# A change to a kernel

A Trainium2 kernel in Tile. Each change is traced through the code before it is run; then its result is given, and at the end why.

## The inputs

From the reference program:

~~~python
D_MODEL = 2048
BATCH = 1
SEQ = 256
DEPTH = 1
GRID_W = 64
CTX_LEN = 256
D_MIX = D_MODEL
HG_WIDTH = D_MIX // 2
HG_HEADS = 8
HG_DK = HG_WIDTH // HG_HEADS
HG_DV = HG_WIDTH // HG_HEADS
HG_CHUNK = 64
RG_WIDTH = D_MIX - HG_WIDTH
RG_BLOCKS = 8
RG_BW = RG_WIDTH // RG_BLOCKS
RG_CONV = 4
RG_C = 8.0
FFN_CONV = 3
D_FF = 11 * D_MODEL // 4
N_PROJ = 5 * HG_WIDTH + 2 * RG_WIDTH
EPS = 1e-6
kernel_name = "hybrid_hgrn2_rglru_dit_trunk"
_first_inputs = setup_inputs
_narrow_inputs = setup_inputs
~~~

The reference program's inputs, by name, type and shape:

~~~text
x: float32 [1, 256, 2048]
c: float32 [1, 2048]
ctx: float32 [1, 256, 2048]
c_ctx: float32 [2048]
w_mod: float32 [1, 2048, 12288]
b_mod: float32 [1, 12288]
norm_g: float32 [1, 4, 2048]
w_in: float32 [1, 2048, 7168]
hg_lower_bounds: float32 [1, 2, 1024]
hg_norm_g: float32 [1, 1024]
rg_conv_w: float32 [1, 4, 1024]
rg_conv_b: float32 [1, 1024]
rg_wa: float32 [1, 2, 8, 128, 128]
rg_ba: float32 [1, 2, 1024]
rg_wx: float32 [1, 2, 8, 128, 128]
rg_bx: float32 [1, 2, 1024]
rg_lambda: float32 [1, 2, 1024]
w_out: float32 [1, 2048, 2048]
ffn_w_up: float32 [1, 2048, 11264]
ffn_conv_w: float32 [1, 3, 11264]
ffn_conv_b: float32 [1, 11264]
ffn_w_down: float32 [1, 5632, 2048]
~~~

## The kernel

This version passes the check below. Parts that the changes do not touch are left out, as marked.

~~~python
from contextlib import ExitStack
import numpy as np
import concourse.bass as bass
import concourse.tile as tile
from concourse import mybir
from concourse._compat import with_exitstack
F32 = mybir.dt.float32
F32R = mybir.dt.float32r
U8 = mybir.dt.uint8
AF = mybir.ActivationFunctionType
OP = mybir.AluOpType
PSUM = bass.MemoryType.PSUM
D = 2048
KC = D // 128
T = 256
NH = 8
DFF = 11 * D // 4
NJ = DFF // 128
GW = 64
GR = T // GW
EPS = 1e-6
_SM = {}
# ... lines 23 to 27 left out
SMALL = _off
EARLY = [("rx", 0), ("rx", 1), ("rx", 2), ("zf", 0), ("zb", 0), ("v", 0)]
ORDER = [("q", 0), ("zf", 1), ("zb", 1), ("rx", 3), ("v", 1), ("q", 1),
# ... lines 31 to 37 left out
BASE = {"q": 0, "zf": 8, "zb": 16, "v": 24, "g": 32, "rx": 40, "rg": 48}
# ... lines 39 to 57 left out
):
    nc = tc.nc
    ctx.enter_context(tc.manual_schedule())
    pe, act, dve, pool = nc.tensor, nc.scalar, nc.vector, nc.gpsimd
    def sub(t, off, dims):
        return bass.AP(tensor=t.tensor, offset=t.offset + off, ap=[list(t.ap[0])] + dims)
    cp = ctx.enter_context(tc.tile_pool(name="cp", bufs=1))
    wp = ctx.enter_context(tc.tile_pool(name="wp", bufs=1))
    mp = ctx.enter_context(tc.tile_pool(name="mp", bufs=2))
    psm = ctx.enter_context(tc.tile_pool(name="psm", bufs=3, space=PSUM))
    psl = ctx.enter_context(tc.tile_pool(name="psl", bufs=2, space=PSUM))
    pss = ctx.enter_context(tc.tile_pool(name="pss", bufs=1, space=PSUM))
    psx = ctx.enter_context(tc.tile_pool(name="psx", bufs=1, space=PSUM))
    def mbank():
        return psm.tile([128, 512], F32, name="mb", tag="mb")
    def lbank():
        return psl.tile([128, 512], F32, name="lv", tag="lv")
    turn = {"s": 0}
    def sbank(which=None):
        if which is None:
            which = turn["s"] = 1 - turn["s"]
        return pss.tile([128, 512], F32, name="sd", tag=f"sd{which}")
    def xbank():
        return psx.tile([128, 512], F32, name="xb", tag="xb")
    sm = cp.tile([128, SMALL], F32, name="sm")
    nc.sync.dma_start(sm, small)
    def P(name, k=0, n=1):
        o = _SM[name] + k
        return sm[:, o:o + n]
    ident = cp.tile([128, 128], F32, name="ident")
    masks = cp.tile([128, 7, 128], U8, name="masks")
    sel = cp.tile([4, 2], F32, name="sel")
    ones = cp.tile([128, 1], F32, name="ones")
    dve.memset(ones, 1.0)
    entries = []
    gens = []
    halves = []
    fetched, ring = {}, {}
    state = {"next": 0, "split": 0, "fetch": 0}
    H = 1024
    LATER = object()
    BACK = ("rg_all", "mod2_all", "mod2_sum", "norms", "mix_gen", "transposes", "gate2", "second_norm", "gate_rows",
            "first_norm")
    RING = 3
    DEPTH = 4
    LEAD = 2
    def add_entry(**e):
        e["half0"] = len(halves)
        e["nh"] = e.get("nh", 2)
        halves.extend((len(entries), h) for h in range(e["nh"]))
        entries.append(e)
    def fetch(upto=None):
        while state["fetch"] < (upto or len(entries)):
            j = state["fetch"]
            if j >= RING:
                e = entries[j - RING]
                if state["next"] <= j - RING if e["nh"] == 0 else state["split"] < e["half0"] + e["nh"]:
                    return
            fetched[j] = wp.tile([128, D], F32, name="wf", tag="wf", bufs=RING)
            n = entries[j]["nh"] * H or D
            nc.sync.dma_start(fetched[j][:, :n], entries[j]["src"])
            state["fetch"] += 1
    def split_to(k, lo=dve):
        while state["split"] <= min(k, len(halves) - 1):
            j, h = halves[state["split"]]
            if j not in fetched or (entries[state["next"]]["nh"] == 0 and j > state["next"] + 1):
                return
            wh = wp.tile([128, H], F32R, name="wh", tag="wh", bufs=DEPTH)
            wl = wp.tile([128, H], F32R, name="wl", tag="wl", bufs=DEPTH)
            w = fetched[j][:, h * H:(h + 1) * H]
            if entries[j].get("hi") == "dve":
                dve.tensor_copy(wh, w)
            else:
                act.activation(wh, w, AF.Copy)
            lo.tensor_tensor(wl, w, wh.bitcast(F32), op=OP.subtract)
            ring[state["split"]] = (wh, wl)
            state["split"] += 1
            fetch()
    def step(which=None):
        later = []
        for g in which or list(gens):
            try:
                if next(g) is LATER:
                    later.append(g)
            except StopIteration:
                gens.remove(g)
        for g in later:
            try:
                next(g)
            except StopIteration:
                gens.remove(g)
    def alive(*names):
        return [g for g in gens if g.__name__ in names]
    def drain():
        while gens:
            step()
    def run(upto):
        while state["next"] < upto:
            i = state["next"]
            e = entries[i]
            for name in e.get("after", ()):
                while alive(name):
                    step(alive(name))
            for c in range(e["nt"]):
                split_to(e["half0"] + c * e["nh"] // e["nt"] + LEAD)
                if "pre" in e:
                    e["pre"](c)
                step()
                e["mm"](c, (lambda h: ring[e["half0"] + h]) if e["nh"] else fetched[i])
            if e.get("done"):
                e["done"]()
            state["next"] += 1
            fetch()
    def run_group(n):
        i = state["next"]
        ps = [entries[i + b]["view"]() for b in range(n)]
        for kc in range(KC):
            for b in range(n):
                k = entries[i + b]["half0"]
                entries[i + b]["mmk"](ps[b], kc, lambda h: ring[k + h], kc)
        for b in range(n):
            entries[i + b]["done"]()
        state["next"] += n
    def tasks_after(gen):
        gens.insert(sum(g.__name__ not in BACK for g in gens), gen)
    def add_s1(src, h, n, after, view=None, hi="act", order=range(KC)):
        box = {}
        nt = n // 128
        per = KC // nt
        def start():
            box["ps"] = mbank()[:, :n] if view is None else view()
            return box["ps"]
        def mmk(ps, kc, get, i):
            wh, wl = get(kc // 8)
            w = slice(kc % 8 * 128, (kc % 8 + 1) * 128)
            hh, hl = h["hh"][:, kc, :n], h["hl"][:, kc, :n]
            pe.matmul(ps, wh[:, w], hh, start=(i == 0), stop=False)
            pe.matmul(ps, wh[:, w], hl, start=False, stop=False)
            pe.matmul(ps, wl[:, w], hh, start=False, stop=(i == KC - 1))
        def mm(c, get):
            if c == 0:
                start()
            for i in range(c * per, (c + 1) * per):
                mmk(box["ps"], order[i], get, i)
        def done():
            g = after(box["ps"])
            if g is not None:
                tasks_after(g)
        add_entry(src=src, nt=nt, mm=mm, mmk=mmk, view=start, done=done, hi=hi)
    pre = ExitStack()
    hp = tc.tile_pool(name="hp", bufs=1, side="right")
    hpool = hp.__enter__()
    h1 = {"hh": hpool.tile([128, KC, 512], F32R, name="hh"), "hl": hpool.tile([128, KC, 512], F32R, name="hl")}
    lp_ = tc.tile_pool(name="oyp", bufs=1)
    oyp = lp_.__enter__()
    oy = oyp.tile([128, KC, T], F32, name="oy")
    ot, yt = oy[:, :NH, :], oy[:, NH:, :]
    tp = pre.enter_context(tc.tile_pool(name="tp", bufs=1))
    xt = [oy.rearrange("p (k a) t -> p k (a t)", a=2), tp.tile([128, KC // 2, 512], F32, name="xt")]
    def xk(kc, n=1):
        h, k = divmod(kc, KC // 2)
        return xt[h][:, k:k + n, :] if n > 1 else xt[h][:, k, :]
    mod1 = {}
    def add_mod1(g, q, after, whole):
        rows = 2 if whole else 4
        def mm(c, get):
            if q == 0:
                mod1["ps"] = sbank(g // 4)
            ps = mod1["ps"][0:rows, :]
            for k in range(4):
                if whole:
                    pe.matmul(ps, cs[:, :, 4 * q + k], get[:, k * 512:(k + 1) * 512],
                              start=(q == 0 and k == 0), stop=(q == 3 and k == 3))
                    continue
                wh, wl = get(k // 2)
                cc = c4[:, 4 * q + k, :]
                s = slice(k % 2 * 512, (k % 2 + 1) * 512)
                pe.matmul(ps, cc, wh[:, s], start=(q == 0 and k == 0), stop=False)
                pe.matmul(ps, cc, wl[:, s], start=False, stop=(q == 3 and k == 3))
        def done():
            if q == 3:
                tasks_after(after(mod1["ps"], sel if rows == 4 else ident[0:2, 0:2]))
        add_entry(src=wmod[g, q], nt=1, nh=0 if whole else 2, mm=mm, done=done)
    s1 = cp.tile([128, 2, KC], F32, name="s1")
    sh1 = cp.tile([128, 2, KC], F32, name="sh1")
    def mod1_sums(ps, sel):
        n = sel.shape[0]
        sb = tp.tile([4, 512], F32, name="msb", tag="msb", bufs=2)[0:n, :]
        act.activation(sb, ps[0:n, :], AF.Copy)
        yield
        if n == 4:
            yield
        for j in range(4):
            pe.matmul(ps[:, 2 * j:2 * j + 2], sb[:, j * 128:(j + 1) * 128], sel, start=True, stop=True)
        yield
        return ps[:, 0:8].rearrange("p (j w) -> p w j", w=2)
    def mod1_shift(g):
        def gen(ps, sel):
            v = yield from mod1_sums(ps, sel)
            b = P("bm", 4 * g, 4)[:, None, :].to_broadcast([128, 2, 4])
            dve.tensor_tensor(sh1[:, :, 4 * g:4 * g + 4], v, b, op=OP.add)
        return gen
    def mod1_scale(g):
        def h1_gen(ps, sel):
# ... lines 262 to 267 left out
            if g:
                yield
            while not xdone:
                yield
            for kc in range(4 * g, 4 * g + 4):
                f = tp.tile([128, 512], F32, name="hf", tag="hf", bufs=2)
                for w in range(2):
                    t = slice(w * 256, (w + 1) * 256)
                    act.activation(h1["hh"][:, kc, t], xk(kc)[:, t], AF.Identity,
                                   bias=sh1[:, w, kc:kc + 1], scale=s1[:, w, kc:kc + 1])
                    (pool if 0 < g < 3 else dve).tensor_scalar(
                        f[:, t], xk(kc)[:, t], s1[:, w, kc:kc + 1], sh1[:, w, kc:kc + 1], op0=OP.mult, op1=OP.add)
                dve.tensor_tensor(h1["hl"][:, kc, :], f, h1["hh"][:, kc, :].bitcast(F32), op=OP.subtract)
                if kc % 2:
                    yield
# ... lines 283 to 285 left out
    def add_early(g, third):
        def mm(c, get):
            wh, wl = get(0)
            b = 2 * third + c
            if g == 0:
                early[b] = (mbank, mbank, mbank, lbank, lbank, xbank)[b]()
            for k in range(4):
                kc = 4 * g + k
                w = slice(c * 512 + k * 128, c * 512 + (k + 1) * 128)
                pe.matmul(early[b], wh[:, w], h1["hh"][:, kc, :], start=(kc == 0), stop=False)
                pe.matmul(early[b], wh[:, w], h1["hl"][:, kc, :], start=False, stop=False)
                pe.matmul(early[b], wl[:, w], h1["hh"][:, kc, :], start=False, stop=(kc == KC - 1))
        def done():
            if g == 3:
                for b in range(2 * third, 2 * third + 2):
                    name, i = EARLY[b]
                    tasks_after(rx_raw(i, early[b]) if name == "rx" else raw(name, early[b]))
        add_entry(src=wearly[g, third], nt=2, nh=1, mm=mm, done=done, after=("h1_gen",))
    due = iter((15, 17, 19, 23, 25, 27, 29, 31, 32, 32, 32, 32))
    todo = [(g, third) for g in range(4) for third in range(3)]
    n = next(due)
    for i in range(32):
        g, q = divmod(i, 4)
        g, kind = divmod(g, 2)
        add_mod1(4 * kind + g, q, (mod1_shift, mod1_scale)[kind](g), i < 16)
        while todo and n == i + 1:
            add_early(*todo.pop(0))
            n = next(due, None)
    n_start = len(entries)
    afters = {
        "rx": lambda b, ps: rx_raw(b, ps), "rg": lambda b, ps: rgate_gen(b, ps), "zf": lambda h, ps: z_gen(h, 0, ps),
        "zb": lambda h, ps: z_gen(h, 1, ps), "v": lambda h, ps: v_gen(h, ps), "q": lambda h, ps: q_gen(h, ps),
        "g": lambda h, ps: g_gen(h, ps)}
    for i, (name, b) in enumerate(ORDER):
        add_s1(win[i], h1, 512 if name in ("rx", "zf", "zb", "v") else 256,
               lambda ps, name=name, b=b: afters[name](b, ps), hi="dve" if name == "rg" else "act")
    n_close = len(entries) - 2
    n_g = len(entries)
    mix = {}
    last = [0, 1, 2, 3, 4, 5, 8, 9, 10, 11, 12, 13, 14, 15, 6, 7]
    for n in range(KC):
        add_s1(wout[n], mix, 256, lambda ps, n=n: out_gen(n, ps), order=last if n == 0 else range(KC))
    n_out = len(entries)
    h2 = {}
    upbox = {}
    def up_view(j, half):
        def f():
            upbox[j, half] = (mbank, lbank)[half]()[:, :T + 2]
            return upbox[j, half]
        return f
    for j in range(NJ):
        add_s1(wup[j], h2, T + 2, lambda ps: None, view=up_view(j, 0))
        add_s1(wup[NJ + j], h2, T + 2, lambda ps, j=j: up_gen(j), view=up_view(j, 1))
    n_up = len(entries)
    dn = {}
    def down_mm(half, kc, tb, wh, wl, ns=(0, 1)):
        ah, al = dn[half * NJ + kc]
        t = slice(tb * 128, (tb + 1) * 128)
        for a, w, first, last in ((ah, wh, True, False), (ah, wl, False, False), (al, wh, False, True)):
            for n in ns:
                s = slice(n * 512, (n + 1) * 512)
                pe.matmul(dn["ps" + str(half)][tb * 2 + n], a[:, t], w[:, s],
                          start=(kc == 0 and first), stop=(kc == NJ - 1 and last))
    def add_down(half, u):
        def mm(c, get):
            kc = 2 * u + c
            if u == 0 and c == 0:
                dn["ps" + str(half)] = [lbank(), lbank(), sbank(), sbank()] if half == 0 else \
                    [xbank(), mbank(), mbank(), mbank()]
            last = u >= NJ // 2 - 2 and half == 1
            if not last:
                for tb in range(2):
                    down_mm(half, kc, tb, *get(c))
                dn.pop(half * NJ + kc)
            elif u == NJ // 2 - 2:
                dn["w", c] = get(c)
            else:
                for ns in (((0, 1),), ((0,), (1,)))[c]:
                    for k in range(4):
                        down_mm(half, NJ - 4 + k, c, *(dn["w", k] if k < 2 else get(k - 2)), ns)
                    for n in ns:
                        final(c, n)
        def pre(c):
            k = half * NJ + 2 * u + c + 2
            if k < 2 * NJ:
                act_split(k)
        def done():
            if u == NJ // 2 - 1:
                if half == 0:
                    tasks_after(down_gen())
        add_entry(src=wdn[half, u], nt=2, mm=mm, done=done, pre=pre)
    for half in range(2):
        for u in range(NJ // 2):
            add_down(half, u)
    nc.sync.dma_start(sel, sel_d)
    fetch()
    def load_x(q):
        nc.sync.dma_start(xk(4 * q, 4), xs[:, 4 * q:4 * q + 4, :])
    load_x(0)
    nc.sync.dma_start(ident, ident_d)
    mf32 = tp.tile([128, 7 * 128], F32, name="mf32")
    cs = cp.tile([128, 2, KC], F32, name="cs")
    c4 = cp.tile([128, KC, 4], F32R, name="c4")
    sg = tp.tile([128, 32], F32, name="csg")
# ... lines 390 to 395 left out
    lb = cp.tile([128, 2 * NH], F32, name="lb")
    oml = cp.tile([128, 2 * NH], F32, name="oml")
    sp4, sp8 = P("c", 0, 16), P("c", 16, 16)
    def gate_consts():
        ss_ = tp.tile([128, 16], F32, name="lbs")
        se = tp.tile([128, 16], F32, name="lbe")
        sr = tp.tile([128, 16], F32, name="lbr")
        la = tp.tile([128, 16], F32, name="la")
        lu = tp.tile([128, 16], F32, name="lu")
        lz = tp.tile([128, 16], F32, name="lz")
        lp = tp.tile([128, 16], F32, name="lp")
# ... lines 407 to 433 left out
    dummy = cp.tile([128, 1], F32, name="dummy")
    def sqrt_table():
        act.activation(dummy, ones, AF.Sqrt)
    def rsqrt(dst, src, scale, t1, t2):
        dve.tensor_scalar(t1, src, scale, EPS, op0=OP.mult, op1=OP.add)
        act.activation(t2, t1, AF.Sqrt)
        dve.reciprocal(dst, t2)
        dve.tensor_tensor(t2, dst, dst, op=OP.mult)
        dve.scalar_tensor_tensor(t2, t2, -0.5, t1, op0=OP.mult, op1=OP.mult)
        dve.scalar_tensor_tensor(dst, t2, 1.5, dst, op0=OP.add, op1=OP.mult)
    rq = cp.tile([128, 3, 16], F32, name="rq")
    def token_sums(sqs, nb, bank=sbank):
        ps = bank()
        for b in range(nb):
            for i, sq in enumerate(sqs):
                pe.matmul(ps[:, b:b + 1], sq[:, b * 128:(b + 1) * 128], ones,
                          start=(i == 0), stop=(i == len(sqs) - 1))
        return ps[:, :nb]
    def spread(cols, nb, bank=sbank):
        ps = bank()
        for b in range(nb):
            pe.matmul(ps[:, b * 128:(b + 1) * 128], cols[:, b:b + 1].to_broadcast([128, 128]), ident,
                      start=True, stop=True)
        return ps[:, :nb * 128]
    xdone = []
    def first_norm():
        qs = tp.tile([128, 2, 512], F32, name="qs0")
        for q in range(4):
            if q < 3:
                load_x(q + 1)
            for i in range(4 * q, 4 * q + 4, 2):
                sq = tp.tile([128, 2, 512], F32, name="sq", tag="sq", bufs=2)
# ... lines 466 to 482 left out
        rb0 = tp.tile([128, 512], F32, name="rb0")
        act.activation(rb0, pb, AF.Copy)
        for kc in range(KC):
# ... lines 486 to 490 left out
    def raw(name, ps):
        o = {"zf": 0, "zb": 512, "v": 1024}[name]
        act.activation(oyf[:, o:o + 512], ps, AF.Copy)
        raws[name] = oyf[:, o:o + 512]
        return
        yield
    fdone = set()
    def rx_raw(b, ps):
        if b < 7:
            o = {0: 8, 1: 6, 2: 14, 3: 12, 4: 6, 5: 14, 6: 6}[b] * T
            t = oyf[:, o:o + 512]
        else:
            while NH - 1 not in fdone:
                yield
            t = hq.tile([128, 2, 512], F32, name="f", tag="f", bufs=1)[:, 0, :]
        act.activation(raster(t[:, :T]), colmaj(ps[:, :T]), AF.Copy)
        act.activation(t[:, T:], ps[:, T:], AF.Copy)
        rgsrc[b] = t
    def raster(t):
        return t.rearrange("p (r w) -> p w r", r=GR)
    def colmaj(t):
        return t.rearrange("p (w r) -> p w r", r=GR)
# ... lines 513 to 517 left out
    gg1 = cp.tile([128, KC], F32, name="gg1")
    s2 = cp.tile([128, KC], F32, name="s2")
    sh2 = cp.tile([128, KC], F32, name="sh2")
    mod2 = {}
    def mod2_fetch(u):
        g, kc = divmod(u, KC)
        if 8 + g < 24 and u not in mod2:
            mod2[u] = mp.tile([128, 512], F32, name="wm", tag="wm", bufs=5)
            nc.sync.dma_start(mod2[u], wmod[8 + g, kc // 4][:, (kc % 4) * 512:(kc % 4 + 1) * 512])
    def mod2_acc(g, acc):
        for kc in range(KC):
            u = KC * g + kc
            for ahead in range(5):
                mod2_fetch(u + ahead)
            w = mod2.pop(u)
            cc = cs[:, 0, kc:kc + 1]
            if kc == 0:
                dve.tensor_scalar(acc, w, cc, None, op0=OP.mult)
            else:
                dve.scalar_tensor_tensor(acc, w, cc, acc, op0=OP.mult, op1=OP.add)
            yield
    def mod2_gen():
        for g in range(12):
            acc = mp.tile([128, 512], F32, name="macc", tag="macc", bufs=2)
            yield from mod2_acc(g, acc)
            gens.append(mod2_sum(g, acc))
# ... lines 544 to 547 left out
        ps = xbank()
# ... lines 549 to 574 left out
    ssq = cp.tile([128, 2 * NH], F32, name="ssq")
    hp2_cm = tc.tile_pool(name="hp2", bufs=1, side="right")
    hq = hp2_cm.__enter__()
    pc = hq.tile([128, 2, T], F32, name="pc")
    pool.memset(pc, 1.0)
    wgs = {}
    def wg_fetch(b):
        if b < NH:
            wgs[b] = hq.tile([128, 4, 128], F32, name="wg", tag="wg")
            nc.sync.dma_start(wgs[b], wgate[b])
    ydone = set()
    def rg_all():
        for b in range(NH):
            while b not in rgsrc:
                yield
            yield from rg_chain(b, rgsrc[b].rearrange("p (a t) -> p a t", a=2))
            ydone.add(b)
    def rg_chain(b, x):
        xh, xl, wh, wl = (hq.tile([128, 512], F32R, name=n, tag=n) for n in ("xh", "xl", "gh", "gl"))
        wg = wgs[b].rearrange("p a n -> p (a n)")
        act.activation(wh, wg, AF.Copy)
        pool.tensor_tensor(wl, wg, wh.bitcast(F32), op=OP.subtract)
        wg_fetch(b + 1)
        xc = hq.tile([128, 2, T], F32, name="xc", tag="xc")
# ... lines 599 to 609 left out
        for d in range(2):
            k = 8 * d + b
            r, iv, th, t = (hq.tile([128, 512], F32, name=n, tag=n) for n in ("r", "iv", "th", "t"))
# ... lines 613 to 641 left out
    def rgate_gen(b, ps):
        while b not in ydone:
            yield
        gl = cp.tile([128, T], F32, name="gl", tag="gl", bufs=1)
        act.activation(raster(gl), colmaj(ps), AF.Gelu_apprx_tanh)
        yield
        pool.tensor_tensor(yt[:, b, :], yt[:, b, :], gl, op=OP.mult)
# ... lines 649 to 652 left out
    def z_gen(h, d, ps):
        if d == 0:
            hd[h] = {"f": hq.tile([128, 2, 512], F32, name="f", tag="f", bufs=1) if h else
                     oyf[:, :1024].rearrange("p (a t) -> p a t", a=2),
                     "k": hq.tile([128, 2, 512], F32, name="k", tag="k", bufs=2)}
        f, k = hd[h]["f"], hd[h]["k"]
        act.activation(k[:, d, :], ps, AF.Sigmoid, scale=-1.0)
        act.activation(f[:, d, :], ps, AF.Sigmoid)
        yield
        o, l = oml[:, 8 * d + h:8 * d + h + 1], lb[:, 8 * d + h:8 * d + h + 1]
        dve.tensor_scalar(f[:, d, :], f[:, d, :], o, l, op0=OP.mult, op1=OP.add)
        dve.tensor_scalar(k[:, d, :], k[:, d, :], o, None, op0=OP.mult)
    def v_gen(h, ps):
        if h:
            vt = hq.tile([128, 512], F32, name="vt", tag="vt")
# ... lines 668 to 674 left out
        v = hq.tile([128, 4, 128], F32, name="v", tag="v", bufs=2)
# ... lines 676 to 680 left out
    def q_gen(h, ps):
        while h and h - 1 in hd:
            yield
        q = hq.tile([128, T], F32, name="q", tag="q")
        act.activation(q, ps, AF.Sigmoid)
        yield
        dve.tensor_tensor(q, q, ps, op=OP.mult)
        yield from tree(h, q)
    def tree(h, q):
        f, k, v = hd[h]["f"], hd[h]["k"], hd[h]["v"]
        qa = hq.tile([128, 2, T], F32, name="qa", tag="qa")
        ks = hq.tile([128, T], F32, name="ks", tag="kc", bufs=3)
        ad = hq.tile([128, 2, 128], F32, name="ad", tag="ad")
# ... lines 694 to 706 left out
        kc, qc = {}, {}
        def join(i):
            dve.copy_predicated(ad, masks[:, i:i + 1, :].to_broadcast([128, 2, 128]), levs.pop(i))
        levs = {}
        for i in range(10):
            hh = 1 << i
            n = T // (2 * hh)
            if 1 < i < 9:
# ... lines 715 to 717 left out
                for b in range(2):
                    s = slice(b * 128, (b + 1) * 128)
                    pe.matmul(bank[:, o + b * 128:o + (b + 1) * 128], kc[i - 2][:, s], qc[i - 2][:, s],
                              start=True, stop=True)
                levs[i - 2] = bank[:, o:o + T].rearrange("p (a b) -> p a b", a=2)
                if i == 2:
                    first = bank[:, 0:T]
            if i == 3:
                act.activation(ad.rearrange("p a b -> p (a b)"), first, AF.Copy)
            elif i % 2 and i > 3:
                join(i - 4)
                join(i - 3)
            if i < 7:
                kv = sub(k, 0, [[2 * hh, n], [512 + hh, 2], [1, hh]])
                qv = sub(qa, hh, [[2 * hh, n], [T - hh, 2], [1, hh]])
                kc[i] = hq.tile([128, T], F32, name="kc", tag="kc", bufs=3)
                qc[i] = hq.tile([128, T], F32, name="qc", tag="qc", bufs=3)
                for dst, src in ((kc[i], kv), (qc[i], sub(qa, T, [[2 * hh, n], [hh - T, 2], [1, hh]]))):
                    act.activation(dst.rearrange("p (n a i) -> p n a i", a=2, i=hh), src, AF.Copy)
                yield LATER
                if i == 3:
                    join(0)
                pool.tensor_tensor(kv, kv, sub(tt, 1, [[2, n], [ts - 1, 2], [0, hh]]), op=OP.mult)
                dve.tensor_tensor(qv, qv, sub(tt, 0, [[2, n], [ts + 1, 2], [0, hh]]), op=OP.mult)
                tn = hq.tile([128, 2, n], F32, name=f"tn{i}", tag=f"tn{i % 2}")
                dve.tensor_tensor(tn, sub(tt, 0, [[ts, 2], [2, n]]), sub(tt, 1, [[ts, 2], [2, n]]), op=OP.mult)
                tt, ts = tn, n
                fdone.add(h)
            if i == 9:
                lev2 = lbank()
                pe.matmul(lev2[:, 0:128], k[:, 0, 0:128], qa[:, 0, 128:T], start=True, stop=True)
                pe.matmul(lev2[:, 128:T], k[:, 1, 128:T], qa[:, 1, 0:128], start=True, stop=True)
            yield
        ax = q.rearrange("p (a b) -> p a b", a=2)
# ... lines 752 to 754 left out
        yield
        pcx = lbank()
        for s in range(2):
            for d in range(2):
                pe.matmul(pcx[:, s * T:(s + 1) * T], k[:, d, T + s * 128:T + (s + 1) * 128], qa[:, d, :],
                          start=(d == 0), stop=(d == 1))
        ac = qa
        act.activation(ac.rearrange("p a b -> p (a b)"), pcx, AF.Copy)
        yield
        po = lbank()[:, :T]
        for b in range(2):
            t = slice(b * 128, (b + 1) * 128)
            for i, (vi, m) in enumerate(((2, ac[:, 0, t]), (3, ac[:, 1, t]), (b, ad[:, b, :]), (1 - b, ax[:, 1 - b, :]))):
                pe.matmul(po[:, t], v[:, vi, :], m, start=(i == 0), stop=(i == 3))
        act.activation(ot[:, h, :], po, AF.Copy)
        sq = qa[:, 0, :]
        act.activation(sq, po, AF.Square)
        yield
        pq = lbank()
        for b in range(2):
            pe.matmul(pq[:, b:b + 1], sq[:, b * 128:(b + 1) * 128], ones, start=True, stop=True)
        dve.tensor_copy(ssq[:, 2 * h:2 * h + 2], pq[:, 0:2])
        del hd[h]
        hdone.add(h)
    def head_norm(h0, n):
        s = slice(2 * h0, 2 * (h0 + n))
        rsqrt(rso[:, s], ssq[:, s], 1.0 / 128, rq[:, 0, s], rq[:, 1, s])
    rso = cp.tile([128, 2 * NH], F32, name="rso")
    def g_gen(h, ps):
        sg = cp.tile([128, T], F32, name="gl", tag="gl", bufs=1)
        act.activation(sg, ps, AF.Silu)
        while h not in normed:
            yield
        dve.scalar_tensor_tensor(ot[:, h, :], ot[:, h, :], P("hg", h), sg, op0=OP.mult, op1=OP.mult)
        pb = spread(rso[:, 2 * h:2 * h + 2], 2)
        dve.tensor_tensor(ot[:, h, :], ot[:, h, :], pb, op=OP.mult)
    normed, hdone = set(), set()
    def norms():
        while NH - 2 not in hdone:
            yield
        yield
        head_norm(0, NH - 1)
        normed.update(range(NH - 1))
        while NH - 1 not in hdone:
            yield
        yield
        head_norm(NH - 1, 1)
        normed.add(NH - 1)
    gens.append(norms())
    run(n_close)
    while alive("q_gen", "norms", "rg_all", "rgate_gen", "rx_raw"):
        step()
    hp2_cm.__exit__(None, None, None)
    mix_cm = tc.tile_pool(name="mixp", bufs=1)
    mixp = mix_cm.__enter__()
    mix["hh"] = mixp.tile([128, KC, T], F32R, name="mh")
    mix["hl"] = mixp.tile([128, KC, T], F32R, name="ml")
    def mix_split(k):
        a, b = (raster, colmaj) if k < NH else ((lambda x: x), (lambda x: x))
        hi, lo, v = a(mix["hh"][:, k, :]), a(mix["hl"][:, k, :]), b(oy[:, k, :])
        act.activation(hi, v, AF.Copy)
        (pool if k % 3 == 1 else dve).tensor_tensor(lo, v, hi.bitcast(F32), op=OP.subtract)
    def mix_gen():
        for k in (0, 1, 2, 3, 4, 5, 8, 9, 10, 11, 12, 13, 14, 15):
            mix_split(k)
            if k % 4 == 3:
                yield
    gens.append(mix_gen())
    run(n_g)
    while alive("g_gen", "mix_gen"):
        step()
    mix_split(6)
    mix_split(7)
    hp.__exit__(None, None, None)
    def transposes():
        for tb in range(2):
            for q in range(4):
                pt = sbank()
                for j in range(4):
                    pe.transpose(pt[:, j * 128:(j + 1) * 128], x1[:, 4 * q + j, tb * 128:(tb + 1) * 128], ident)
                act.activation(x1t[:, tb, q * 512:(q + 1) * 512], pt, AF.Copy)
                yield
    def act_split(k):
        kc = k % NJ
        ah, al = (ap_.tile([128, T], F32R, name=n, tag=n, bufs=4) for n in ("ah", "al"))
        act.activation(ah, actt[:, kc, :], AF.Copy)
        dve.tensor_tensor(al, actt[:, kc, :], ah.bitcast(F32), op=OP.subtract)
        dn[k] = (ah, al)
    def up_gen(j):
        while not normed2:
            yield
        t = upp.tile([128, 2, T], F32, name="ut", tag="ut", bufs=2)
        u = mp.tile([128, 512], F32, name="macc", tag="macc", bufs=2).rearrange("p (w t) -> p w t", w=2)
        b = upp.tile([128, 2, 2], F32, name="ub", tag="ub", bufs=2)
        for w in range(2):
            ch = w * NJ + j
            p = upbox.pop((j, w))
            dve.tensor_tensor(u[:, w, :], p[:, :T], rb2, op=OP.mult)
            dve.tensor_scalar(b[:, w, 0:1], p[:, T:T + 1], -1.0, None, op0=OP.mult)
            dve.scalar_tensor_tensor(b[:, w, 1:2], b[:, w, 0:1], fws[:, ch:ch + 1], P("fb", ch), op0=OP.mult, op1=OP.add)
            act.activation(t[:, w, :], u[:, w, :], AF.Identity, bias=b[:, w, 1:2], scale=P("fw", 2 * NJ + ch))
        yield
        for w in range(2):
            ch = w * NJ + j
            dve.scalar_tensor_tensor(t[:, w, 1:], u[:, w, :T - 1], P("fw", ch), t[:, w, 1:], op0=OP.mult, op1=OP.add)
            dve.scalar_tensor_tensor(t[:, w, :T - 1], u[:, w, 1:], P("fw", 4 * NJ + ch), t[:, w, :T - 1],
                                     op0=OP.mult, op1=OP.add)
            e = t[:, w, 0::T - 1]
            w02 = sub(sm, _SM["fw"] + ch, [[4 * NJ, 2]])
            dve.scalar_tensor_tensor(e, w02, b[:, w, 0:1], e, op0=OP.mult, op1=OP.add)
        yield
        act.activation(t[:, 0, :], t[:, 0, :], AF.Gelu_apprx_tanh)
        pool.tensor_tensor(actt[:, j, :], t[:, 0, :], t[:, 1, :], op=OP.mult)
    xq = ctx.enter_context(tc.tile_pool(name="xq", bufs=1, side="right"))
    h2_cm = tc.tile_pool(name="h2p", bufs=1, side="right")
    h2p = h2_cm.__enter__()
    x1 = xq.tile([128, KC, T], F32, name="x1")
    nc.sync.dma_start(x1, xr)
    op_cm = tc.tile_pool(name="op", bufs=1, side="right")
    opp = op_cm.__enter__()
    mg = oy
    sacc = opp.tile([128, T], F32, name="sacc")
    sqs = {}
    def out_gen(n, ps):
        sqs[n] = opp.tile([128, T], F32, name="sqm", tag="sqm", bufs=2) if n else sacc
        act.activation(sqs[n], ps, AF.Square)
        if 0 < n < KC - 1:
            pool.tensor_tensor(sacc, sacc, sqs[n], op=OP.add)
        if n < KC - 1:
            act.activation(mg[:, n, :], ps, AF.Identity, scale=gg1[:, n:n + 1])
        else:
            sqs["last"] = ps
        return
        yield
    run(n_out - 1)
    fws = masks.rearrange("p l t -> p (l t)").bitcast(F32)[:, :2 * NJ]
    pool.tensor_tensor(fws, P("fw", 0, 2 * NJ), P("fw", 2 * NJ, 2 * NJ), op=OP.add)
    pool.tensor_tensor(fws, fws, P("fw", 4 * NJ, 2 * NJ), op=OP.add)
    pool.tensor_scalar(fws, fws, -1.0, None, op0=OP.mult)
    h2["hh"] = h2p.tile([128, KC, T + 2], F32R, name="h2h")
    h2["hl"] = h2p.tile([128, KC, T + 2], F32R, name="h2l")
    v = sh2[:, :, None].to_broadcast([128, KC, 2])
    act.activation(h2["hh"][:, :, T:], v, AF.Copy)
    dve.tensor_tensor(h2["hl"][:, :, T:], v, h2["hh"][:, :, T:].bitcast(F32), op=OP.subtract)
    run(n_out)
    split_to(entries[n_out + 2]["half0"] - 2)
    sqrt_table()
    drain()
    rb = opp.tile([128, T], F32, name="rb2")
    c = rq[:, :, 0:2]
    rsqrt(c[:, 0, :], token_sums([sacc, sqs[KC - 1]], 2), 1.0 / D, c[:, 1, :], c[:, 2, :])
    pb = spread(c[:, 0, :], 2)
    def residual(eng, ks, r=rb):
        s = slice(ks[0], ks[-1] + 1)
        eng.tensor_tensor(mg[:, s, :], mg[:, s, :], r[:, None, :].to_broadcast([128, len(ks), T]), op=OP.mult)
        eng.tensor_tensor(x1[:, s, :], x1[:, s, :], mg[:, s, :], op=OP.add)
    def scaled(ks):
        for n in ks:
            act.activation(h2["hh"][:, n, :T], x1[:, n, :], AF.Identity, scale=s2[:, n:n + 1])
            dve.scalar_tensor_tensor(h2["hl"][:, n, :T], x1[:, n, :], s2[:, n:n + 1],
                                     h2["hh"][:, n, :T].bitcast(F32), op0=OP.mult, op1=OP.subtract)
    residual(dve, range(0, 1), pb)
    act.activation(rb, pb, AF.Copy)
    residual(pool, range(10, 13))
    residual(dve, range(1, 2))
    scaled(range(0, 1))
    act.activation(mg[:, KC - 1, :], sqs["last"], AF.Identity, scale=gg1[:, KC - 1:])
    residual(dve, range(2, 3))
    scaled(range(1, 2))
    residual(dve, range(3, 5))
    scaled(range(2, 3))
    split_to(entries[n_out + 2]["half0"] - 1, lo=pool)
    residual(pool, range(13, 16))
    residual(dve, range(5, 7))
    scaled(range(3, 5))
    residual(dve, range(7, 10))
    scaled(range(5, 16))
    for ks in (range(0, 4), range(4, 8), range(8, 12), range(12, 16)):
        s = slice(ks[0], ks[-1] + 1)
        act.activation(mg[:, s, :], x1[:, s, :], AF.Square)
        if ks[0]:
            pool.tensor_tensor(mg[:, 0:4, :], mg[:, 0:4, :], mg[:, s, :], op=OP.add)
        if ks[0] == 4:
            split_to(entries[n_out + 2]["half0"] + 0)
    qs = mp.tile([128, 512], F32, name="macc", tag="macc", bufs=2)
    pool.tensor_tensor(qs, mg[:, 0:2, :].rearrange("p k t -> p (k t)"), mg[:, 2:4, :].rearrange("p k t -> p (k t)"),
                       op=OP.add)
    normed2 = []
    def second_norm():
        yield
        yield
        yield
        c = rq[:, :, 2:4]
        rsqrt(c[:, 0, :], token_sums([qs[:, :T], qs[:, T:]], 2), 1.0 / D, c[:, 1, :], c[:, 2, :])
        yield
        act.activation(rb2, spread(c[:, 0, :], 2), AF.Copy)
        normed2.append(1)
    gens.append(second_norm())
    run_group(2)
    rb2 = cp.tile([128, T], F32, name="gl", tag="gl", bufs=1)
    op_cm.__exit__(None, None, None)
    mix_cm.__exit__(None, None, None)
    lp_.__exit__(None, None, None)
    ap_ = ctx.enter_context(tc.tile_pool(name="ap", bufs=1, reuse_waits="tile"))
    x1t = ap_.tile([128, 2, D], F32, name="x1t")
    actt = ap_.tile([128, NJ, T], F32, name="actt")
    x1f = x1.rearrange("p k t -> p (k t)")
    gacc = x1f[:, :D]
    up_cm = tc.tile_pool(name="upp", bufs=1, reuse_waits="tile")
    upp = up_cm.__enter__()
    run(n_out + 4)
    gens.append(transposes())
    run(n_out + 12)
    def gate2():
        due = 0.0
        for g in range(4):
            for _ in mod2_acc(12 + g, gacc[:, g * 512:(g + 1) * 512]):
                due += 2.0
                while due >= 1:
                    due -= 1
                    yield
    gens.append(gate2())
    run(n_up - 2)
    act_split(0)
    act_split(1)
    run(n_up)
    drain()
    up_cm.__exit__(None, None, None)
    h2_cm.__exit__(None, None, None)
    dp = ctx.enter_context(tc.tile_pool(name="dp", bufs=1, reuse_waits="tile"))
    gt = dp.tile([128, D], F32, name="gt")
    yg = dp.tile([128, 2, D], F32, name="yg")
    gr = yg[:, 1, :]
    st, base = rso[:, 0:8], rso[:, 8:10]
    def gate_rows():
        nc.sync.dma_start(gt, rows[0:1, :].to_broadcast([128, D]))
        nc.sync.dma_start(gr, rows[1:2, :].to_broadcast([128, D]))
        yield
        for n in range(4):
            s = slice(n * 512, (n + 1) * 512)
            ps = mbank()
            pe.matmul(ps, ones.to_broadcast([128, 128]), gacc[:, s], start=True, stop=True)
            dve.tensor_tensor(gt[:, s], ps, gt[:, s], op=OP.add)
            dve.scalar_tensor_tensor(gt[:, s], gt[:, s], -0.5, gr[:, s], op0=OP.mult, op1=OP.mult)
            yield
    def square(half, tb, n):
        sq = dp.tile([128, 512], F32, name="sqd", tag="sqd", bufs=2)
        k = tb * 4 + half * 2 + n
        act.activation(sq, dn["ps" + str(half)][tb * 2 + n], AF.Square, accum_out=st[:, k:k + 1])
    def gated(half, tb, n):
        s = slice(half * 1024 + n * 512, half * 1024 + (n + 1) * 512)
        dve.tensor_tensor(yg[:, tb, s], dn["ps" + str(half)][tb * 2 + n], gt[:, s], op=OP.mult)
    def down_gen():
        for i in range(4):
            gated(0, *divmod(i, 2))
            yield
            square(0, *divmod(i, 2))
        yield
        for tb in range(2):
            a = base[:, tb:tb + 1]
            dve.tensor_scalar(a, st[:, 4 * tb:4 * tb + 1], 1.0 / D, EPS, op0=OP.mult, op1=OP.add)
            dve.scalar_tensor_tensor(a, st[:, 4 * tb + 1:4 * tb + 2], 1.0 / D, a, op0=OP.mult, op1=OP.add)
    def final(tb, n):
        k = slice(4 + tb, 5 + tb)
        t, r, e, a = rq[:, 0, k], rq[:, 1, k], rq[:, 2, k], base[:, tb:tb + 1]
        if n == 0:
# ... lines 1021 to 1031 left out
        for n in (3, 0, 1, 2):
            s = slice(n * 512, (n + 1) * 512)
            if n == 3:
                act.activation(yg[:, tb, s], yg[:, tb, s], AF.Identity, scale=r)
                pool.tensor_tensor(yg[:, tb, s], yg[:, tb, s], x1t[:, tb, s], op=OP.add)
            else:
                dve.scalar_tensor_tensor(yg[:, tb, s], yg[:, tb, s], r, x1t[:, tb, s],
                                         op0=OP.mult, op1=OP.add)
        for n in (0, 1, 2, 3):
            s = slice(n * 512, (n + 1) * 512)
            (nc.sync, act)[n % 2 * tb].dma_start(out[tb * 128:(tb + 1) * 128, s], yg[:, tb, s])
    sqrt_table()
    gens.append(gate_rows())
    run(len(entries))
    drain()
def _cols(a):
    a = np.asarray(a)
    return a.reshape(-1, 128).T
def _blocks(w):
    k, n = w.shape
    return w.reshape(k // 128, 128, n // 128, 128).transpose(2, 1, 0, 3).reshape(n // 128, 128, k)
def _layout(i):
    x = i["x"][0]
    cm = x.reshape(GR, GW, D).transpose(1, 0, 2).reshape(T, D)
    tok = np.concatenate([cm, i["ctx"][0]], axis=0)
    chan = lambda a: a.reshape(a.shape[0], KC, 128).transpose(2, 1, 0)
    small = np.concatenate([
        _cols(i["c"]), _cols(i["c_ctx"]), _cols(i["norm_g"]), _cols(i["b_mod"]), _cols(i["hg_lower_bounds"]),
# ... lines 1060 to 1079 left out
_INS = ["small", "xs", "xr", "rows", "wmod", "wearly", "win", "wout", "wup", "wdn", "wgate", "ident", "masks", "sel"]
def kernel(**inputs):
# ... lines 1082 to 1088 left out
    for name in _INS:
        a = np.ascontiguousarray(laid[name])
        arrays[f"in_{name}_dram"] = a
        args.append(nc.dram_tensor(f"in_{name}_dram", a.shape, _mybir.dt.from_np(a.dtype), kind="ExternalInput").ap())
    args.append(nc.dram_tensor("out_0_dram", (T, D), _mybir.dt.float32, kind="ExternalOutput").ap())
# ... lines 1094 to 1098 left out
~~~

## The check

Each version is built for the chip and then run in the instruction-level simulator with its race detector on. The run must end, and the outputs must be finite and agree with the reference within bounds. A version can fail by a data race, a semaphore race, a deadlock, NaN or inf, wrong values, a read of memory that it has not written, or a refusal by the build. The simulator fills memory that was never written with NaN and refuses most reads of bytes that still belong to an earlier tile. Tile gives a tile its slot at its first write; tiles of one tag take their slots in the order in which the code first writes them, while other ready work may be reordered; a deadlock over slots is found when the kernel is built.

## Change 1, to the kernel above

~~~diff
--- before.py
+++ after.py
@@ -101,6 +101,7 @@
     RING = 3
     DEPTH = 4
     LEAD = 2
+    more = {"halves": ()}
     def add_entry(**e):
         e["half0"] = len(halves)
         e["nh"] = e.get("nh", 2)
@@ -122,8 +123,9 @@
             j, h = halves[state["split"]]
             if j not in fetched or (entries[state["next"]]["nh"] == 0 and j > state["next"] + 1):
                 return
-            wh = wp.tile([128, H], F32R, name="wh", tag="wh", bufs=DEPTH)
-            wl = wp.tile([128, H], F32R, name="wl", tag="wl", bufs=DEPTH)
+            pool_, d = (more["wp"], 4) if state["split"] in more["halves"] else (wp, DEPTH)
+            wh = pool_.tile([128, H], F32R, name="wh", tag="wh", bufs=d)
+            wl = pool_.tile([128, H], F32R, name="wl", tag="wl", bufs=d)
             w = fetched[j][:, h * H:(h + 1) * H]
             if entries[j].get("hi") == "dve":
                 dve.tensor_copy(wh, w)
@@ -159,7 +161,7 @@
                 while alive(name):
                     step(alive(name))
             for c in range(e["nt"]):
-                split_to(e["half0"] + c * e["nh"] // e["nt"] + LEAD)
+                split_to(e["half0"] + c * e["nh"] // e["nt"] + e.get("lead", (LEAD, LEAD))[c % 2])
                 if "pre" in e:
                     e["pre"](c)
                 step()
@@ -168,15 +170,16 @@
                 e["done"]()
             state["next"] += 1
             fetch()
-    def run_group(n):
-        i = state["next"]
-        ps = [entries[i + b]["view"]() for b in range(n)]
+    def run_group(n, between):
+        es = entries[state["next"]:state["next"] + n]
+        ps = [e["view"]() for e in es]
         for kc in range(KC):
-            for b in range(n):
-                k = entries[i + b]["half0"]
-                entries[i + b]["mmk"](ps[b], kc, lambda h: ring[k + h], kc)
-        for b in range(n):
-            entries[i + b]["done"]()
+            between(kc)
+            for a, b in ((0, 0), (1, 0), (0, 1)):
+                for p, e in zip(ps, es):
+                    e["mmp"](p, kc, a, b, ring[e["half0"] + kc // 8][a], kc == 0 and a + b == 0, kc == KC - 1 and b == 1)
+        for e in es:
+            e["done"]()
         state["next"] += n
     def tasks_after(gen):
         gens.insert(sum(g.__name__ not in BACK for g in gens), gen)
@@ -194,6 +197,8 @@
             pe.matmul(ps, wh[:, w], hh, start=(i == 0), stop=False)
             pe.matmul(ps, wh[:, w], hl, start=False, stop=False)
             pe.matmul(ps, wl[:, w], hh, start=False, stop=(i == KC - 1))
+        def mmp(ps, kc, a, b, w, first, last):
+            pe.matmul(ps, w[:, kc % 8 * 128:(kc % 8 + 1) * 128], h[("hh", "hl")[b]][:, kc, :n], start=first, stop=last)
         def mm(c, get):
             if c == 0:
                 start()
@@ -203,7 +208,7 @@
             g = after(box["ps"])
             if g is not None:
                 tasks_after(g)
-        add_entry(src=src, nt=nt, mm=mm, mmk=mmk, view=start, done=done, hi=hi)
+        add_entry(src=src, nt=nt, mm=mm, mmp=mmp, view=start, done=done, hi=hi)
     pre = ExitStack()
     hp = tc.tile_pool(name="hp", bufs=1, side="right")
     hpool = hp.__enter__()
@@ -330,13 +335,16 @@
     upbox = {}
     def up_view(j, half):
         def f():
-            upbox[j, half] = (mbank, lbank)[half]()[:, :T + 2]
+            upbox[j, half] = (mbank, xbank if j == 2 else lbank)[half]()[:, :T + 2]
             return upbox[j, half]
         return f
     for j in range(NJ):
         add_s1(wup[j], h2, T + 2, lambda ps: None, view=up_view(j, 0))
         add_s1(wup[NJ + j], h2, T + 2, lambda ps, j=j: up_gen(j), view=up_view(j, 1))
     n_up = len(entries)
+    for i, lead in enumerate(((3, 3), (3, 3), (4, 5), (6, 7))):
+        entries[n_out - 4 + i]["lead"] = lead
+    GROUP = 4
     dn = {}
     def down_mm(half, kc, tb, wh, wl, ns=(0, 1)):
         ah, al = dn[half * NJ + kc]
@@ -872,6 +880,8 @@
     nc.sync.dma_start(x1, xr)
     op_cm = tc.tile_pool(name="op", bufs=1, side="right")
     opp = op_cm.__enter__()
+    more["wp"] = opp
+    more["halves"] = [entries[n_out]["half0"] + i for i in (0, 1, 3, 5)]
     mg = oy
     sacc = opp.tile([128, T], F32, name="sacc")
     sqs = {}
@@ -897,10 +907,9 @@
     act.activation(h2["hh"][:, :, T:], v, AF.Copy)
     dve.tensor_tensor(h2["hl"][:, :, T:], v, h2["hh"][:, :, T:].bitcast(F32), op=OP.subtract)
     run(n_out)
-    split_to(entries[n_out + 2]["half0"] - 2)
     sqrt_table()
     drain()
-    rb = opp.tile([128, T], F32, name="rb2")
+    rb = sacc
     c = rq[:, :, 0:2]
     rsqrt(c[:, 0, :], token_sums([sacc, sqs[KC - 1]], 2), 1.0 / D, c[:, 1, :], c[:, 2, :])
     pb = spread(c[:, 0, :], 2)
@@ -915,42 +924,42 @@
                                      h2["hh"][:, n, :T].bitcast(F32), op0=OP.mult, op1=OP.subtract)
     residual(dve, range(0, 1), pb)
     act.activation(rb, pb, AF.Copy)
-    residual(pool, range(10, 13))
     residual(dve, range(1, 2))
-    scaled(range(0, 1))
+    scaled(range(0, 2))
     act.activation(mg[:, KC - 1, :], sqs["last"], AF.Identity, scale=gg1[:, KC - 1:])
-    residual(dve, range(2, 3))
-    scaled(range(1, 2))
-    residual(dve, range(3, 5))
-    scaled(range(2, 3))
-    split_to(entries[n_out + 2]["half0"] - 1, lo=pool)
-    residual(pool, range(13, 16))
-    residual(dve, range(5, 7))
-    scaled(range(3, 5))
-    residual(dve, range(7, 10))
-    scaled(range(5, 16))
-    for ks in (range(0, 4), range(4, 8), range(8, 12), range(12, 16)):
-        s = slice(ks[0], ks[-1] + 1)
-        act.activation(mg[:, s, :], x1[:, s, :], AF.Square)
-        if ks[0]:
-            pool.tensor_tensor(mg[:, 0:4, :], mg[:, 0:4, :], mg[:, s, :], op=OP.add)
-        if ks[0] == 4:
-            split_to(entries[n_out + 2]["half0"] + 0)
-    qs = mp.tile([128, 512], F32, name="macc", tag="macc", bufs=2)
-    pool.tensor_tensor(qs, mg[:, 0:2, :].rearrange("p k t -> p (k t)"), mg[:, 2:4, :].rearrange("p k t -> p (k t)"),
-                       op=OP.add)
+    residual(dve, range(2, 4))
+    residual(dve, range(4, 6))
+    scaled(range(2, 6))
+    split_to(entries[n_out + GROUP]["half0"] - 1)
+    residual(dve, range(6, 9))
+    scaled(range(6, 9))
+    def between(kc):
+        if kc == 2:
+            residual(dve, range(9, 12))
+            scaled(range(9, 12))
+        if kc == 5:
+            residual(dve, range(12, 16))
+            scaled(range(12, 16))
+        if kc in (8, 10):
+            split_to(entries[n_out + GROUP]["half0"] + (kc - 8) // 2)
+        if kc >= 12:
+            s = slice(4 * (kc - 12), 4 * (kc - 11))
+            act.activation(mg[:, s, :], x1[:, s, :], AF.Square)
+            if kc > 12:
+                dve.tensor_tensor(mg[:, 0:4, :], mg[:, 0:4, :], mg[:, s, :], op=OP.add)
     normed2 = []
     def second_norm():
         yield
-        yield
-        yield
         c = rq[:, :, 2:4]
         rsqrt(c[:, 0, :], token_sums([qs[:, :T], qs[:, T:]], 2), 1.0 / D, c[:, 1, :], c[:, 2, :])
         yield
         act.activation(rb2, spread(c[:, 0, :], 2), AF.Copy)
         normed2.append(1)
+    run_group(GROUP, between)
+    qs = mp.tile([128, 512], F32, name="macc", tag="macc", bufs=2)
+    dve.tensor_tensor(qs, mg[:, 0:2, :].rearrange("p k t -> p (k t)"), mg[:, 2:4, :].rearrange("p k t -> p (k t)"),
+                      op=OP.add)
     gens.append(second_norm())
-    run_group(2)
     rb2 = cp.tile([128, T], F32, name="gl", tag="gl", bufs=1)
     op_cm.__exit__(None, None, None)
     mix_cm.__exit__(None, None, None)
@@ -962,7 +971,7 @@
     gacc = x1f[:, :D]
     up_cm = tc.tile_pool(name="upp", bufs=1, reuse_waits="tile")
     upp = up_cm.__enter__()
-    run(n_out + 4)
+    run(n_out + 6)
     gens.append(transposes())
     run(n_out + 12)
     def gate2():
~~~

### Trace

1. The diff, hunk by hunk.
 - `more = {"halves": ()}`: a new dictionary read in `split_to`.
 - `split_to`: some halves take `wh`/`wl` from `more["wp"]`, tags "wh"/"wl", bufs 4.
 - `run`: the lead comes from `e.get("lead", (LEAD, LEAD))[c % 2]`.
 - `run_group(n, between)`: n banks, order hh, lh, hl per kc, via `mmp`; `between(kc)` is called first.
 - `up_view`: j == 2 half 1 takes `xbank`.
 - Leads for entries n_out-4 to n_out-1; `GROUP = 4`.
 - `opp` becomes the extra pool; halves half0(n_out)+{0,1,3,5}.
 - `split_to(... - 2)` is removed; `rb = sacc`.
 - The residual/scaled schedule is rewritten, partly inside `between`; `qs` is made after the group.
 - `run(n_out + 4)` becomes `run(n_out + 6)`.

2. Half numbers. Let B = half0(n_out). Entries n_out..n_out+3 hold halves B..B+7. The wout entries n_out-4..n_out-1 hold B-8..B-1. Each has nt = 256//128 = 2 and nh = 2, so trip c calls `split_to(half0 + c + lead)`. Entry n_out-4: B-8+3 = B-5, then B-4. n_out-3: B-3, B-2. n_out-2: c=0: B-4+4 = B; c=1: B-4+1+5 = B+2. n_out-1: B-2+6 = B+4; c=1: B-2+1+7 = B+6. Later `split_to(entries[n_out+4]["half0"]-1)` is B+7.

3. Are there enough slots? `opp` takes B, B+1, B+3, B+5 (four slots, one use each). `wp` (DEPTH 4) takes B+2, B+4, B+6, B+7. In `wp` order: ..., B-4, B-3, B-2, B-1, B+2, B+4, B+6, B+7. B+2 replaces B-4, split at n_out-2 c=1. B-4 is half 0 of n_out-2. Its mm at c=0 covers i 0..7, which is kc 0..7 for order range(KC), so half B-4 was fully read before c=1's split. Here per = 16//2 = 8. B+4 at n_out-1 c=0 replaces B-3, read by n_out-2 c=1, traced earlier. B+6 at n_out-1 c=1 replaces B-2, read in c=0. B+7 replaces B-1, after `run(n_out)`. Every reuse follows its last read.

4. Fetch availability. With RING = 3, entry j is fetched when entry j-3's halves are all split. At n_out-2 c=0, split reaches B: entry n_out is fetched once entry n_out-3 is split (B-5). Done. At n_out-1 c=1, B+6 needs entry n_out+3, fetched once entry n_out's B+1 is split; `fetch()` follows each split. B+7 is the same. So no early return, since `nh == 0` does not hold for these. `ring` is keyed before `run_group` reads it.

5. When is `more["wp"]` set against the first split of B? `opp` opens before `run(n_out - 1)`, and `more["halves"]` is set there. What had been split beforehand? `run(n_g)` precedes, with ordinary lead 2, so at most a couple of halves of wout[0]. B comes 32 halves later. Fine.
 The first test `state["split"] in more["halves"]` with `()` is False; the tuple evaluates `more["wp"]` only in the true branch.

6. `opp` space: 4·4 KiB·2 = 32 KiB new, minus `rb` 1 KiB. The right side holds x1 (16 KiB) and h2 (16·258·4·2 = 33,024 B), sacc and sqm 3 KiB, opp 32 KiB: 86,592 B. Left: oy 16 KiB, mix 32 KiB. wp: 3·8 + 8·4 = 56 KiB. mp: wm bufs 5·2 KiB = 10, macc 4: 14 KiB. Sum so far: 86,592 + 120,832 = 207,424 B. cp is still to be added: SMALL (elided lines 23 to 27), ident 512, masks 896, sel 8, s1 and sh1 128 each, cs 128, c4 256, gl 1 KiB, others.
 Bound from the code: SMALL includes fw 3·88 = 264 and fb 88 columns, c 32, bm 96, norm and bounds, so roughly 550 columns or more, 2.2 KiB. cp comes to about 5.5 to 6 KiB. The total is near 207,424 + 6,000 = 213,400 B. The usable size is about 208 KiB = 212,992 B per the Trainium skill's "SBUF — State Buffer". This must be added up in bytes.

7. Byte sum of cp. Columns of SMALL: c 16, c_ctx 16, norm_g (unknown; perhaps 4·16), b_mod 12288/128 = 96, bounds 16 or so, conv weights of rx, gates, hg 8, fw 264, fb 88. Known printed: 32 + 96 + 264 + 88 + 8 = 488 columns, 1952 B, at the least. NJ = 5632/128 = 44, so 2·NJ = 88 holds; `P("fw", 4*NJ+ch)` reaches 264.
 Other cp tiles: ident 512, masks 7·128 = 896, sel 8, ones 4, s1 128, sh1 128, cs 128, c4 256, lb 64, oml 64, dummy 4, rq 192, gg1 64, s2 64, sh2 64, ssq 64, gl 1024, rso 64. Sum: 512+896 = 1408; +12 = 1420; +384 = 1804; +256 = 2060; +128 = 2188; +4 = 2192; +192 = 2384; +192 = 2576; +64 = 2640; +1024 = 3664; +64 = 3728. With 1952: 5680 B.
 The total is 213,104 B before padding and before the elided columns, against about 212,800. That is about 300 B over, if the pools are all live together.

8. Are they all live? `h2p` tiles are written before `run(n_out)`, while `sqm`, `mixp`, `oyp` stay open until after `run_group`. `opp` opens above `h2p` on the right, so it is stacked on h2p's full extent. `wp`, `mp`, `cp` live throughout. Each size is rechecked. wf: D=2048·4 = 8 KiB, three: 24. wh/wl: 1024·4 = 4 KiB, eight: 32. mix: 16·256·4 = 16 KiB each, 32. oy: 16. mp: `wm` 5·2 KiB, `macc` 2·2 KiB: 14. Left: 24+32+32+16+14 = 118 KiB = 120,832. Right: 16,384 + 33,024 + 1024 + 2048 + 32,768 = 85,248 B. Step 6's 86,592 was wrong. Corrected total: 120,832 + 85,248 + 5680 = 211,760 B.

9. So about 1,100 B remain against about 212,800. Elided columns: norm_g, lower bounds, conv and gate biases. `P("c",0,16)` aside, norm_g of several D-vectors is 16 columns each (64 B); bounds 16; RG parameters for 8 blocks with a few rows: conv 4·8, biases and lambda tens. About 150 columns give 600 B. That would fit, with about 500 B for padding. The sum cannot be closed because lines 23 to 27 are unseen; elided cp tiles could also add. The tight sum looks tuned to fit (GROUP and four slots), but that proves nothing.

10. PSUM. Banks: psm 3, psl 2, pss 2 (sd0, sd1), psx 1: 8. The group opens views for n_out..n_out+3: mbank, lbank (j=0), mbank, lbank (j=1). At that time `sqs["last"]` holds an mbank of entry n_out-1, read by ACT `mg[:, KC-1]` before the group. `pb` is an sbank. The group takes two mbanks and two lbanks; all free without each other. Next j=2: mbank and xbank, then j=3 mbank and lbank.
 `up_gen(j)` waits on `normed2`. run(n_out+6) covers j=2: mbank third slot; x bank free after mod2 sums drained. Afterwards j=3 at n_out+6 needs a fourth mbank, requiring up_gen(0) to have issued reads.

11. Steps until then. After the group: `done` inserts up_gen(0), up_gen(1) before; then second_norm is appended. run(n_out+6): entries n_out+4 and +5; nt = 258//128 = 2, so four steps. Step 1: second_norm first yield. Step 2: rsqrt, token sums, yield. Step 3: rb2, normed2. Step 4: up_gens pass and run. token_sums and spread use sbanks, free. So up_gen(0) reads are issued before j=3's mbank. up_gen(2) is added after. `upbox.pop` frees nothing itself; the slot is released by its last read. Good.
 `rb2` is bound before the generator runs, as is `x1t` before transposes.

12. gl tag `rb2`: the first write is in step 3; old g_gen users are done.

13. `per = KC // nt` with nt 2 = 8. Entry n_out+4 splits: half0+c+2 from B+8. `between` splits B+8 at kc 8 and B+9 at kc 10. wp slots: B+8 replaces B+2, read by the group at kc 0..7 (entry n_out+1 half 0); B+9 replaces B+4 (entry n_out+2 half 0), also kc < 8. At kc == 8 `between` precedes kc 8's matmuls, but kc 7's are issued. B+10 replaces B+6 (entry n_out+3 half 0), B+11 replaces B+7 (kc 8..15), after the group. Fetch of n_out+4 needs n_out+1 split. Fine.

14. `mmp` flags: first is kc 0 with a=b=0; last is kc 15 with b=1, the final product of order hh, lh, hl. One group per bank. `h["hl"]` widths are n = 258. Operands are F32R both sides.

15. Are scaled chunks written before reading? kc 0..8 are scaled before the group. `between(2)` writes 9..11, `between(5)` 12..15. First reads at kc 9 and 12. `scaled` needs x1 after residual, the same ranges: 0,1,2-3,4-5,6-8,9-11,12-15 cover all 16. mg[15] is written before residual 12-15.
 Squares overwrite mg at kc 12..15, s = 0-4, 4-8, 8-12, 12-16: after residual. The `h2` tails are written before.

16. `rb = sacc`: token_sums reads sacc through PE, then `act.activation(rb, pb)` writes it, after; the dependency is tracked. `residual` default `r=rb` holds sacc. sqs[KC-1] is untouched.

17. `qs`: macc tag, created after the group; second_norm reads it later. mod2 users of macc: done before `drain()`. up_gen takes macc next, two slots: up_gen(0) and (1) `u` come after token_sums reads of qs. up_gen(0) takes the other slot, up_gen(1) the qs slot, whose PE reads were issued in step 2. Fine.

18. opp close: B's tiles are read by the group, closed after. `ap` opens on the left with `reuse_waits="tile"`; the dead left pools' reads are tracked by tile. The left top ap: 16+44+8 = 68 KiB over oy+mix 48 KiB now extends into former opp space; upp adds about 4 KiB. Those tiles are written after the group in issue order, and the releases depend on all accessors. Whether `reuse_waits="tile"` covers a right pool's space is not printed; x1t is first written by transposes after that. PE and Tile order hold.
 
19. drain after `run(n_out)`: gens include the last `out_gen`; independent of the new slots. `split_to` inside e["lead"] issues ACT copies ahead of `out_gen` reads; mbank release follows later on the same ACT queue, while the wp slots that the splits wait on are freed by issued matmuls. No cycle.

20. Forecast: no ordering, coverage or flag fault is found. The riskiest new access is wp slot reuse by B+8 at `kc in (8, 10)`, closed by `kc // 8` having moved to half 1. The remaining risk is the 32 KiB in `opp`, about 1 KiB under the limit before unseen columns. A pass is expected.

Verdict before the run: it passes the check (chance of passing: 76 in 100).

### Result

The version deadlocked.

~~~text
DeadlockException: Deadlock detected!
Tile wf_8162 (needed by I-8163, InstDMACopy from kernel.py::119) is waiting for a slot of tag 'wf' (without tag= or offset=, a tile's tag is its name) of pool 'wp' (bufs=3); all of that tag's slots are held by wf_7850, wf_7978, wf_8052.
Tile sd_8210 (needed by I-8211, InstMatmult from kernel.py::842) is waiting for a slot of tag 'sd1' of pool 'pss' (bufs=1); all of that tag's slots are held by sd_8127.
Tile ut_8116 (needed by I-8122, InstActivation from kernel.py::863) is waiting for a slot of tag 'ut' (without tag= or offset=, a tile's tag is its name) of pool 'upp' (bufs=2); all of that tag's slots are held by ut_8054, ut_8065.
If the tiles on a line above must be live at the same time, raise bufs= for their tag or give some of them another tag.
  line 1103, in kernel: with _tile.TileContext(nc) as tc:
~~~

## Trying a fix

The third `ut` tile waits while `ut_8054` and `ut_8065` hold both slots. With `GROUP = 4`, `run_group` queues up_gen(0) and up_gen(1) together. Both pass `normed2` in the fourth step of `run(n_out + 6)`; then up_gen(2) is queued. In step five they issue only their middle part, and up_gen(2) issues its `act.activation(t[:, w, :], ...)`, line 863. The Gelu and Pool multiply that free the first `ut` follow in step six, the Gelu behind that activation on ACT. The `sd1` (line 842) and `wf` waits are consistent with ACT copies stuck there too. A repair must supply a third `ut` slot or finish both generators sooner; the slot leaves the group and its schedule intact. `u` and `b` end in the middle part, so two suffice.

~~~diff
--- before.py
+++ after.py
@@ -852,5 +852,5 @@
         while not normed2:
             yield
-        t = upp.tile([128, 2, T], F32, name="ut", tag="ut", bufs=2)
+        t = upp.tile([128, 2, T], F32, name="ut", tag="ut", bufs=3)
         u = mp.tile([128, 512], F32, name="macc", tag="macc", bufs=2).rearrange("p (w t) -> p w t", w=2)
         b = upp.tile([128, 2, 2], F32, name="ub", tag="ub", bufs=2)
~~~

Up_gen(2) takes the free third slot; up_gen(3) starts two steps later, after the Gelu and multiply of the first two are issued. At most three `ut` tiles overlap. The cost is 2 KiB in `upp`, opened after `opp`, `mixp` and `oyp` close: about 198 KiB with `ap`, x1 and h2, under 208 KiB. The remaining risk is a race or second deadlock hidden behind this one, or the reuse of the old `opp` bytes; a pass is likelier. Chance of passing: 84 in 100.

The patched version passed the check.

The run confirms that a third `ut` slot cures the fault, for the check; the patched version was not run on a chip. The cost is 2 KiB in `upp`; no overlap is given up. "must supply" is too narrow: holding `up_gen(2)` back would also do. "starts two steps later" is wrong: `up_gen(3)` follows two entries of two trips, four steps. The byte total rests on left-out lines and stays unproven.

## Why change 1 failed

A slot is held until its tile's last use, and under `tc.manual_schedule()` a write that waits in an engine's queue holds back that use when the use itself, or an instruction that it depends on, stands behind the write in the same queue. Here the last reader of the first `ut` is the Pool multiply, which needs the Gelu, and the Gelu stands on ACT behind the activation of `up_gen(2)`. The first half agrees with the message, the second comes from the printed order, which `tc.manual_schedule()` fixes. In the passing kernel `up_gen(0)` and `up_gen(1)` ran together too, but in steps 6, 7 and 8, and `up_gen(2)` was inserted only after step 8.

On a chip. The build stops while the instructions are being ordered, so no program exists and nothing reaches a chip.

The trace in hindsight. Step 11 counted the trips correctly, "Step 4: up_gens pass and run", but asked only whether `mbank` is released, and said of the third generator only "up_gen(2) is added after". One more trip, step 5, would have shown parts 2, 2 and 1 in one call, with both Gelus still to come.

Step 17 checked only two takers of `macc`. That tag survives a third, because part 2 is the last reader of `u`, yet the question was never put to `ut`, whose last reader is in part 3. Step 18 used `upp` only for its size. Step 19's "No cycle" covered only the early splits. Step 20 was therefore wrong to name the space in `opp` as the remaining risk.

The printed `bufs=2`, the two `yield`s inside `up_gen` after its wait, and the new group of four were enough to find it. The half numbers of steps 2 to 4 and 13 recount correctly.

To carry over. When a change alters how many generators wait behind one flag, or when that flag is set, list the parts issued in each `step()` until the backlog clears, and compare each tile's last reader with the first write of the tile that takes its slot, tag by tag.
